# A change to a kernel

A Trainium2 kernel in raw Bass. Each change is traced through the code before it is run; then its result is given, and at the end why.

## The inputs

From the reference program:

~~~python
D_MODEL = 1024
BATCH = 1
SEQ = 128
DEPTH = 1
DEC_BATCH = 1
DEC_SEQ = 512
PAST_LEN = 128
GRID_W = 64
CONV_WIDTH = D_MODEL // 2
DN_HEADS = 4
DN_DK = (D_MODEL // 2) // DN_HEADS
DN_DV = (D_MODEL // 2) // DN_HEADS
DN_KEY = DN_HEADS * DN_DK
DN_VAL = DN_HEADS * DN_DV
CHUNK = 64
D_FF = 2816
N_MOD = 9
EPS = 1e-6
PROJ_DIM = 3 * CONV_WIDTH + 2 * DN_KEY + 2 * DN_VAL + 4 * DN_HEADS
SPLITS = [CONV_WIDTH, 2 * CONV_WIDTH, 3 * CONV_WIDTH,
          3 * CONV_WIDTH + 2 * DN_KEY + DN_VAL,
          3 * CONV_WIDTH + 2 * DN_KEY + 2 * DN_VAL]
kernel_name = "hybrid_conv_gdn_macaron_diffusion_step"
_drawn_inputs = setup_inputs
def setup_inputs(seed: int = 0) -> dict:
    key = jax.random.key(seed)
    ks = jax.random.split(key, 24)
    nrm = lambda k, shape, s: jax.random.normal(k, shape, jnp.float32) * s
    gain = lambda k, shape: 1.0 + 0.02 * jax.random.normal(k, shape, jnp.float32)
    dt = jnp.exp(jax.random.uniform(ks[15], (DEPTH, 2, DN_HEADS), jnp.float32,
                                    np.log(1e-3), np.log(1e-1)))
    return {
        "x_prompt": nrm(ks[0], (BATCH, SEQ, D_MODEL), 1.0),
        "x_sample": nrm(ks[1], (DEC_BATCH, DEC_SEQ, D_MODEL), 1.0),
        "state_dn_fwd": nrm(ks[2], (DEC_BATCH, DEPTH, DN_HEADS, DN_DK, DN_DV), 1.0),
        "state_dn_bwd": nrm(ks[3], (DEC_BATCH, DEPTH, DN_HEADS, DN_DK, DN_DV), 1.0),
        "c": nrm(ks[4], (DEC_BATCH, D_MODEL), 1.0),
        "c_ctx": nrm(ks[5], (D_MODEL,), 1.0),
        "w_ada": nrm(ks[6], (DEPTH, D_MODEL, N_MOD * D_MODEL), 0.5 * D_MODEL ** -0.5),
        "b_ada": nrm(ks[7], (DEPTH, N_MOD * D_MODEL), 0.02),
        "norm_ffn1": gain(ks[8], (DEPTH, D_MODEL)),
        "w_ffn1_in": nrm(ks[9], (DEPTH, D_MODEL, 2 * D_FF), D_MODEL ** -0.5),
        "w_ffn1_out": nrm(ks[10], (DEPTH, D_FF, D_MODEL), D_FF ** -0.5),
        "norm_mix": gain(ks[11], (DEPTH, D_MODEL)),
        "w_mix_in": nrm(ks[12], (DEPTH, D_MODEL, PROJ_DIM), D_MODEL ** -0.5),
        "conv_w": nrm(ks[13], (DEPTH, 3, CONV_WIDTH), 3 ** -0.5),
        "dn_conv_w": nrm(ks[14], (DEPTH, 3, 2 * DN_KEY + DN_VAL), 3 ** -0.5),
        "dn_a_log": jnp.log(jax.random.uniform(ks[16], (DEPTH, 2, DN_HEADS), jnp.float32, 1.0, 16.0)),
        "dn_dt_bias": dt + jnp.log(-jnp.expm1(-dt)),
        "dn_norm": gain(ks[17], (DEPTH, DN_DV)),
        "w_mix_out": nrm(ks[18], (DEPTH, CONV_WIDTH + DN_VAL, D_MODEL), (CONV_WIDTH + DN_VAL) ** -0.5),
        "norm_ffn2": gain(ks[19], (DEPTH, D_MODEL)),
        "w_ffn2_in": nrm(ks[20], (DEPTH, D_MODEL, 2 * D_FF), D_MODEL ** -0.5),
        "w_ffn2_out": nrm(ks[21], (DEPTH, D_FF, D_MODEL), D_FF ** -0.5),
        "norm_final": gain(ks[22], (D_MODEL,)),
    }
def setup_inputs(seed=0):
    import zlib
    import numpy as np
    out = dict(_drawn_inputs(seed))
    spreads = {}
    factors = {'state_dn_bwd': 2.887,
     'norm_ffn1': 8.0,
     'dn_norm': 64.0,
     'norm_ffn2': 21.738,
     'norm_final': 7.935}
    for name, (base, spread) in spreads.items():
        noise = np.random.default_rng([zlib.crc32(name.encode()), seed]).standard_normal(out[name].shape)
        drawn = base * np.exp(spread * noise) if base else spread * noise
        out[name] = __import__('jax').numpy.asarray(drawn.astype(out[name].dtype))
    for name, factor in factors.items():
        out[name] = (out[name] * factor).astype(out[name].dtype)
    return out
~~~

## The kernel

This version passes the check below. Parts that the changes do not touch are left out, as marked.

~~~python
from contextlib import ExitStack
import numpy as np
import concourse.bass as bass
from concourse import mybir
F32 = mybir.dt.float32
F32R = mybir.dt.float32r
BF16 = mybir.dt.bfloat16
ALU = mybir.AluOpType
ACT = mybir.ActivationFunctionType
P = 128
D = 1024
KD = D // P
TP, TS = 128, 512
T = TP + TS
TH = T // 2
NC = T // P
FF = 2816
KF = FF // P
# ... lines 19 to 45 left out
OW = 512
NH = 8
NPL = KF - 2 * NH
OB = ((0, 4, 5, 6, 7), (1, 2, 3, 0, 4))
BX, BY, BZ, BW = (4, 5), (0, 1), (6, 7), (2, 3)
def p_four(k, j):
    return 4 * k + j
def p_left(k, j):
    return 4 * NH + 3 * k + j
def p_right(k, j):
    return 7 * NH + NPL + 2 * k + j
def p_plain(c, r):
    return (7 + 2 * c) * NH + NPL * c + r
# ... lines 59 to 108 left out
def hybrid_layer(nc, x_prompt, x_sample, state_f, state_b, c, c_ctx, w_ada, b_ada, norm1, w1i, w1o, norm_mix,
# ... lines 110 to 112 left out
    with ctx:
        sem = lambda name: ctx.enter_context(nc.semaphore(name))
        place = {"at": 16512}
        def sb(name, shape, dt, at=None):
            size = int(np.prod(shape[1:])) * (2 if dt == BF16 else 4)
            if at is None:
                at = place["at"]
                place["at"] += (size + 31) // 32 * 32
            return nc.alloc_sbuf_tensor_at(name, shape, dt, offset=at)
        x = sb("x", [P, KD, T], F32)
        at_h = place["at"]
        h_hi = sb("h_hi", [P, KD, T + 2], F32R)
        h_lo = sb("h_lo", [P, KD, T + 2], F32R)
        at_g = place["at"]
        place["at"] += 2 * 4 * KF * T
        at_wraw = place["at"]
        w_raw = sb("w_raw", [P, 2, KD * P], F32)
        at_whi = place["at"]
# ... lines 131 to 153 left out
        KB = 1024
# ... lines 155 to 174 left out
        B = 4 * T
# ... lines 176 to 214 left out
        sub = {name: sb("sub_" + name, [P, BS, BS], F32, at=at_g + 32 * B + 1024 * i)
               for i, name in enumerate(("u", "n", "x", "xt", "tmp", "mask"))}
        xx = sb("sub_xx", [P, 2, BS, BS], F32, at=at_ssq)
        neg2, tmp2 = (sb(n, [P, 2, BS, BS], F32, at=at_wraw + 2048 * i) for i, n in enumerate(("sub_n2", "sub_tmp2")))
# ... lines 219 to 224 left out
        spots = [at_g + 40 * B + 2048 * i for i in range(4)] + [at_h + 2048 * i for i in range(18)] + \
# ... lines 226 to 257 left out
        w3_hi = sb("w3_hi", [P, KD * P], F32R, at=at_h + 6 * 4 * (T + 2) + 16)
        w3_lo = sb("w3_lo", [P, KD * P], F32R, at=at_h + 4 * (KD + 6) * (T + 2) + 16)
# ... lines 260 to 263 left out
        yo_lo = sb("yo_lo", [P, 4, T], F32R, at=at_g + 28 * B)
        U1 = [sb(f"U1{a}", [P, OW], F32, at=at_h + 2 * KB * a) for a in range(2)]
        U3 = [sb(f"U3{a}", [P, OW], F32, at=at_h + 4 * KB + 2 * KB * a) for a in range(2)]
        yo = sb("yo", [P, NC, D], F32, at=at_h + 12 * KB)
# ... lines 268 to 276 stand in the diff
        at_x = 16512
        xs = sb("xs", [P, NH, OW], F32, at=at_x)
        xs_lo = sb("xs_lo", [P, NH, OW], F32R, at=at_x)
        gp_hi = sb("gp_hi", [P, NPL, T], F32R, at=at_x)
        at_far = at_g + KF * B
        gs_hi = sb("gs_hi", [P, NH, 4, 2 * P], F32R, at=at_far)
        s4_at = (at_x + 16 * KB, at_far + 32 * KB)
        s4 = [sb(f"s4_{i}", [P, 4, 2 * P], F32, at=at) for i, at in enumerate(s4_at)]
# ... lines 285 to 292 stand in the diff
        g2_lo = sb("g2_lo", [P, KF, T], F32R, at=at_g)
        g2_hi = sb("g2_hi", [P, KF, T], F32R, at=at_g + GB)
        hf = sb("hf", [P, KD, T], F32, at=at_g + 14 * B)
        xn = [sb(f"xn{i}", [P, T], F32, at=at_g + (12 + i) * B) for i in range(2)]
        xb = sb("xb", [P, KD, T], F32, at=at_g + 14 * B)
        d_xb = nc.dram_tensor("d_xb", [KD, P, T], F32).ap()
        d_gate = nc.dram_tensor("d_gate", [2, D], F32).ap()
        d_ws = nc.dram_tensor("d_ws", [4, NH, P, OW], F32).ap()
# ... lines 301 to 304 left out
        V = [{n: twin(f"{n}_{f}", [P, 4, TH], at_g + GB + 2 * VB * i, VB) for i, n in enumerate(names)}
             for f, names in enumerate((("T2", "T1", "T3", "T4"), ("T2", "T3", "T1", "T4")))]
        B11, B21, B22 = (twin(n, [P, 4, TH], at_h + 2 * VB * i, VB) for i, n in enumerate(("B11", "B21", "B22")))
        w_more = sb("w_more", [P, 2, KD * P], F32, at=at_h + 6 * VB)
        w_first = [sb(f"w_first{f}", [P, 2, KD * P], F32, at=at_g + NP[f] * B) for f in range(2)]
        assert 6 * VB + 8 * KD * P <= 2 * 4 * KD * (T + 2)
        at_ring = at_g + GB + 8 * VB
        S2, S3, S1 = (twin(n, [P, HW4], at_ring + 8 * HW4 * i, 4 * HW4) for i, n in enumerate(("S2", "S3", "S1")))
        S4f = sb("S4f", [P, HW4], F32, at=at_ring + 24 * HW4)
        assert 24 * HW4 + 4 * HW4 <= 2 * GB - GB - 8 * VB
        A11, A22 = (twin(n, [P, HW4], at_whi + 8 * HW4 * i, 4 * HW4) for i, n in enumerate(("A11", "A22")))
        A12, S4 = (twin(n, [P, HW4], at_wlo + 8 * HW4 * i, 4 * HW4) for i, n in enumerate(("A12", "S4")))
# ... lines 317 to 348 left out
        sum_rdy, oh_rdy, op_rdy, pr_done = sem("sum_rdy"), sem("oh_rdy"), sem("op_rdy"), sem("pr_done")
# ... lines 350 to 378 left out
        in_sel, st_sel, SEL_ST = pair("in_sel"), sem("st_sel"), 16 * 8
        st_lt, in_lt = sem("st_lt"), sem("in_lt")
        st_qk, in_ke, in_qk = (pair(n) for n in ("st_qk", "in_ke", "in_qk"))
        kg_rdy, qg_rdy, w_mm, wt_rdy, v_mm, vn_rdy, o_mm, o_read, s_mm, s_rdy = (pair(n) for n in (
            "kg_rdy", "qg_rdy", "w_mm", "wt_rdy", "v_mm", "vn_rdy", "o_mm", "o_read", "s_mm", "s_rdy"))
        osq_rdy, oq_rdy, osum, ort_rdy, orr_rdy, oz_rdy, ob_mm, on_rdy, yh_rdy, yl_rdy = (sem(n) for n in (
            "osq_rdy", "oq_rdy", "osum", "ort_rdy", "orr_rdy", "oz_rdy", "ob_mm", "on_rdy", "yh_rdy", "yl_rdy"))
# ... lines 386 to 392 stand in the diff
        ws_in, WS_IN = (in_sum, sem("ws_in")), 16 * 4 * NH
        nf_in, NF_IN = in_id, 16
        inverted, second_done = ((lambda t, i=i: (r_rdy, 6 + 2 * t + i + 1)) for i in range(2))
# ... lines 396 to 398 left out
        g_made = lambda f, i: (gp_rdy, i + (KF * f + 1))
        g_before = lambda f, s: g_made(f, s + (NP[f] - 1 - S0[f]))
        n_rdy, tsum = (lambda f, k: (vsum, 12 * f + k + 1)), (lambda f, n: (vsum, 12 * f + KD + n + 1))
        hf_rdy, th_rdy = (lambda f, k: (vhi, 17 * f + k + 1)), (lambda f, i: (vhi, 17 * f + KD + i + 1))
        tl_rdy = lambda f, i: (vlo, 7 * f + i + 1)
        SA0 = (0, NP[0])
        summed = lambda n: (cp_rdy, 2 * (n // KD) + 2) if n % KD == 0 else (ac_rdy, 14 * (n // KD) + 2 * (n % KD))
# ... lines 406 to 418 stand in the diff
                          view(d_xb[0, 0, P * t + 32 * b:], [[T, 32], [32 * T, D // 32], [1, 32]])).then_inc(in_rows, 16)
        PIECES = ((0, 0, TP, 0, 0), (0, TP, TH, 1, TP), (1, 0, TH, 1, TH))
        def strip_col(n):
# ... lines 422 to 451 left out
        def _(sp):
# ... lines 453 to 465 left out
            def load_half(n, j, col):
                if n >= ADA:
                    sp.wait_ge(ada_mm, n - ADA + 1)
                sp.dma_start(ada_w[:, n % ADA, :].rearrange("p (k f) -> p k f", k=2),
                             ada_v[:, 2 * j:2 * j + 2, col:col + D]).then_inc(ada_in[n % ADA], 16)
# ... lines 471 to 473 left out
            def load_columns(n):
                if n > 1:
                    sp.wait_ge(*summed(n - 2))
                sp.dma_start(raw_at(n)[:, :], ada_v[:, n % KD, (4 + n // KD) * D:(5 + n // KD) * D]
# ... lines 478 to 480 left out
            for j in range(2):
                load_quarter(j, j, D)
            for u in range(2):
                load_w(u, u, w_in_v[0][:, :, u * FF:u * FF + P], KD, wait=False)
            for j in range(2):
                load_quarter(2 + j, j, D + 512)
# ... lines 487 to 492 left out
            for half in range(2):
                for k in range(4):
                    load_ada(8 + 4 * half + k, k, 4 * half + k, 2 * D, 2 * D)
                    if k == 1:
                        for n in ((0, 1), (3,))[half]:
                            load_columns(n)
                load_in(half + 2)
                for n in ((2,), (4, 5, 6))[half]:
# ... lines 501 to 503 left out
            def load_out_columns(u0, src):
                for q in range(3 * KD):
                    k0, k1 = KO[q % 3]
                    load_w(u0 + q, q % 2, src[:, k0:k1, P * (q // 3):P * (q // 3) + P], k1 - k0)
                    if q == 2:
                        sp.wait_ge(op_rdy, 7 * SE[0])
                        sp.wait_ge(pr_done, 7 * SE[0])
# ... lines 511 to 515 left out
            def load_out_rows():
# ... lines 517 to 519 left out
                for n in range(R_ALL):
                    if n == 4:
                        sp.wait_ge(pr_done, LAST + 5)
                    if n == 6:
                        sp.wait_ge(*c12_rdy(SE[1] - 1))
                    if n >= 8:
# ... lines 526 to 532 stand in the diff
                        for j in range(2):
                            sp.dma_start(gb[:, j, :], d_gate[j:j + 1, :].to_broadcast([P, D])).then_inc(in_rows, 16)
                    if n >= 12 and n % 2 == 0 and (n - 12) // 2 < 4 * NC:
                        turned_rows(sp, (n - 12) // 2)
                    if n == p_right(3, 1):
                        sp.dma_start(nf_b[:, :], norm_f.rearrange("(a f) -> a f", a=1).to_broadcast([P, D])
# ... lines 539 to 588 left out
            def prep_store(g):
                i, d = divmod(g, 2)
                n = step(PREPARED[i], d)
                if d == 1 and i % 2 == 0:
                    for e in range(0 if i else 1, 2):
                        sp.wait_ge(ls_rdy, i + e if i else 1)
                        sp.dma_start(lt_view(step(PREPARED[i], e) if e == 0 else NC - PREPARED[i] if i else 0),
                                     LTp[e][:, :, :]).then_inc(st_lt, 16)
# ... lines 597 to 602 left out
            def pack(b):
                if b == 1:
                    sp.wait_ge(u_read, 1)
                sp.wait_ge(st_lt, 16 * (3, NC, NC)[b])
# ... lines 607 to 618 left out
            def load_sel(n):
# ... lines 620 to 622 left out
                for half in range(2):
                    sp.dma_start(sel[:, n % 2, 2 * half:2 * half + 2, :].rearrange("p a (h c) -> p (a h) c", c=BS),
                                 view(d_sel[n // 2, (2 * half * HEADS * chunks_of(n // 2) + n % 2) * P * BS:],
                                      [[BS, P], [chunks_of(n // 2) * P * BS, 2 * HEADS], [1, BS]])
                                 ).then_inc(in_sel[n % 2], 16)
            def load_lt(n):
                if n > 0:
                    sp.wait_ge(*nt_rdy(n - 1, 2))
                sp.wait_ge(st_lt, 16 * NC)
                sp.dma_start(LT[:, :, :], lt_view(n)).then_inc(in_lt, 16)
# ... lines 633 to 687 left out
            def load_ke(n, d):
# ... lines 689 to 691 left out
                sp.dma_start(ke[d][:, :, :], view(d_ke[n, d], [[CW, P], [1, CW]])).then_inc(in_ke[d], 16)
            def load_o(n, d):
# ... lines 694 to 696 left out
                sp.dma_start(QK[d][:, :, :], view(d_qk[n, d], [[CW, P], [1, CW]])).then_inc(in_qk[d], 16)
                if n > 0:
                    sp.dma_start(qg[d][:, :, :], view(d_qg[n, d], [[CW, P], [1, CW]])).then_inc(in_qk[d], 16)
# ... lines 700 to 746 left out
        def _(pe):
            def unit(u, slot, kt, hi, lo, a_slot, start=True, stop=True, k0=0, h_wait=None, wide=True,
# ... lines 749 to 751 left out
                for k in range(kt):
                    if h_wait is not None:
                        pe.wait_ge(*h_wait(k))
                    wh = w_hi[:, slot, k * P:k * P + P]
                    wl = w_lo[:, slot, k * P:k * P + P]
# ... lines 757 to 849 left out
            def first_pair():
                def tile(k, b, units=(0, 1)):
                    for s in units:
                        wh, wl = (w[:, s, k * P:k * P + P] for w in (w_hi, w_lo))
# ... lines 854 to 856 left out
                def first(k, units=(0, 1)):
# ... lines 858 to 888 left out
                for s in range(2):
                    for k in range(4, KD):
                        tile(k, 1, (s,))
                    for k in range(2):
                        wh, wl = (w[:, s, k * P:k * P + P] for w in (w_hi, w_lo))
# ... lines 894 to 912 left out
            def product(s, p, to, w, v, again=False):
                pe.wait_ge(op_rdy, 7 * s + (p + 1))
                for k in range(4):
                    wh, wl = (t[:, k * P:k * P + P] for t in w[0:2])
# ... lines 917 to 919 left out
                last.then_inc(pr_done, 1)
            def seven(f, s, q):
                X, Y, Z, W = xyzw[q]
                T1, T2, T3, T4 = (V[f][n] for n in ("T1", "T2", "T3", "T4"))
                first = isinstance(s, int) and s == S0[f]
                early = isinstance(s, int) and s < S0[f] + 2
                if early:
                    acc_wait(A_OUT[f] // 2 - 2 + (1 if first else 2), 0)
                    pe.wait_ge(*tl_rdy(f, 4 if first else 6))
# ... lines 929 to 934 left out
                if early:
                    acc_wait(A_OUT[f] // 2 - 2 + (1 if first else 2), 1)
# ... lines 937 to 1124 left out
            def w_product(n, d, s_in):
                pe.wait_ge(in_ke[d], 16 * n)
# ... lines 1127 to 1147 left out
            def o_product(n, d, half):
                s_in = s_of(n, d)
                pe.wait_ge(vn_rdy[d], n + 1)
                pe.wait_ge(in_qk[d], 16 * (2 * n + 1))
# ... lines 1152 to 1229 left out
            def pair_tile(k, wait=None, units=(0, 1)):
# ... lines 1231 to 1233 left out
                for s in units:
                    wh, wl = (w[:, s, k * P:k * P + P] for w in (w_hi, w_lo))
                    for n, (w, m) in enumerate(((wh, hi), (wh, lo), (wl, hi))):
# ... lines 1237 to 1241 left out
            def mix_out(j):
                s = 2 if j == 2 else j % 2
                pe.wait_ge(lo_ready, U_MO + j + 1)
                for k in range(KD):
                    hi, lo = (yc_hi, yc_lo) if k < 4 else (yo_hi, yo_lo)
                    wh, wl = (w[:, k * P:k * P + P] for w in ((w3_hi, w3_lo) if j == 2 else (w_hi[:, s], w_lo[:, s])))
                    for n, (w, m) in enumerate(((wh, hi), (wh, lo), (wl, hi))):
# ... lines 1249 to 1278 left out
            unit(U_F2I + 2, 0, KD, h_hi, h_lo, 2)
            acc_wait(A_F2I // 2 + 1, 1)
            unit(U_F2I + 3, 1, KD, h_hi, h_lo, 1)
            for i in range(2, NP[1]):
# ... lines 1283 to 1289 stand in the diff
                return last
            def block_rows(k, i, a, low):
                at = slice(P * a, P * a + P)
                return gs_hi[:, k, i, at], low[:, at]
            def first_tile(k, half):
                return gs_hi[:, k, 3, P * half:P * half + P], g2_lo[:, k + NH * half, 0:P]
            def four(k):
                lows = (g2_lo[:, k, P:3 * P], xs_lo[:, k, 2 * P:4 * P], g2_lo[:, k, 3 * P:5 * P], xs_lo[:, k, 0:2 * P])
                for j, (i, banks) in enumerate(((0, BX), (3, BY), (1, BZ), (2, BW))):
                    p = p_four(k, j)
# ... lines 1300 to 1307 left out
            def left(k):
                p = p_left(k, 0)
# ... lines 1310 to 1327 left out
            def right(k):
                p = p_right(k, 0)
# ... lines 1330 to 1334 left out
                if k % 4 == 0:
                    pe.wait_ge(*rows_of(4 * NH + NPL + k // 4))
# ... lines 1337 to 1340 left out
            def plain(c, t, r, **more):
                at = slice(P * t, P * t + P)
                return stripe(p_plain(c, r), more.pop("bank", OB[c][t]), gp_hi[:, r, at], g2_lo[:, 2 * NH + r, at], **more)
            for ready in (c11_rdy, u2_rdy, c21_rdy, c12_rdy):
                pe.wait_ge(*ready(SE[1] - 2))
# ... lines 1346 to 1349 left out
            for r in range(NPL):
                pe.wait_ge(*lo_of(p_plain(0, r)))
                pe.wait_ge(*rows_of(4 * NH + r))
                for t in range(NC):
                    last = plain(0, t, r, stop=r == NPL - 1)
                    if r == NPL - 1 and t < NC - 1:
# ... lines 1356 to 1359 left out
            for r in range(2):
                pe.wait_ge(*lo_of(p_plain(1, r)))
# ... lines 1362 to 1366 left out
            for r in (2, 3):
                pe.wait_ge(*lo_of(p_plain(1, r)))
                for t in range(2):
                    plain(1, t, r)
            pe.wait_ge(*lo_of(p_plain(1, NPL - 1)))
            for t in range(NC - 1):
                for r in range(4 if t < 2 else 2, NPL):
# ... lines 1374 to 1376 left out
            for part in range(2):
                for r in range(2, NPL):
                    last = plain(1, NC - 1, r, bank=6 + part, start=r == 2, stop=r == NPL - 1,
                                 f0=OW // 2 * part, f1=OW // 2 * part + OW // 2)
                last.then_inc(oc_done, 1)
        @block.scalar
        def _(act):
# ... lines 1384 to 1407 left out
            nc.scalar.activation(vec[:, :], ps[0][:, 0:NROWS], ACT.Copy).then_inc(vec_rdy, 1)
            nc.scalar.activation(bada[:, :], ps[0][:, P:P + 9 * KD], ACT.Copy).then_inc(vec_rdy, 1)
# ... lines 1410 to 1420 left out
            def ada_out(n, width, dst=ada_r):
# ... lines 1422 to 1424 left out
                nc.scalar.activation(dst[:, 0:width], adap[:, 0:width], ACT.Copy).then_inc(ada_row, 1)
# ... lines 1426 to 1429 left out
            def spread_out(m):
                act.wait_ge(sum_mm, 2 * m + 1)
                nc.scalar.activation(rinv[:, 0:4 * P], ps[4][:, :], ACT.Copy)
                nc.scalar.activation(rinv[:, 4 * P:T], ps[5][:, 0:P], ACT.Copy).then_inc(r_rdy, 1)
# ... lines 1434 to 1445 left out
            nc.scalar.activation(rms[:, :], rms[:, :], ACT.Sqrt, bias=eps[:, :], scale=1.0 / D).then_inc(rt_rdy, 1)
# ... lines 1447 to 1474 left out
            def part_hi(f, i, v, src):
                if i < 4:
                    act.wait_ge(*tsum(f, i))
                nc.scalar.activation(v[0][:, :, :], src, ACT.Copy).then_inc(vhi, 1)
# ... lines 1479 to 1493 left out
            def operand_hi(s, p, w, src):
                nc.scalar.activation(w[0][:, :], src, ACT.Copy).then_inc(oh_rdy, 1)
# ... lines 1496 to 1511 left out
            def seven(f, s, q, prep=True, before_c11=lambda: None):
                X, Y, Z, W = xyzw[q]
                first = isinstance(s, int) and s == S0[f]
                if not first:
                    act.wait_ge(*c12_rdy(s - 1))
                    nc.scalar.activation(c12, c12, ACT.Silu).then_inc(act_ev, 1)
                act.wait_ge(pr_done, 7 * s + 1)
                if not first:
                    act.wait_ge(*u2_rdy(s - 1))
                nc.scalar.activation(p1, X, ACT.Copy).then_inc(act_ev, 1)
                hi_last(f, s, q, ((mm_done, U_OUT[f]),) * 2 if first else ((pr_done, 7 * s - 1), (pr_done, 7 * s)))
                if first:
                    part_hi(f, 5, B21, hf[:, 4:KD, 0:TH])
                    part_hi(f, 6, B22, hf[:, 4:KD, TH:T])
                    for i in range(2):
                        act.wait_ge(*tl_rdy(f, 4))
                        nc.scalar.activation(B11[i][:, :, :], b11_g[i][:, :, :].bitcast(F32), ACT.Copy).then_inc(vhi, 1)
                if prep:
                    hi_a11(f, s + 1, 1 - q, (pr_done, 7 * s + 1))
                before_c11()
                act.wait_ge(pr_done, 7 * s + 5)
                act.wait_ge(*g_before(f, s))
                nc.scalar.activation(c11, X, ACT.Silu).then_inc(act_ev, 1)
                if prep:
                    hi_four(f, s + 1, 1 - q, (pr_done, 7 * s + 5))
            def halve_hi(f, k):
                last = 7 * (SE[f] - 1)
                act.wait_ge(pr_done, last + (6 if k >= 12 else ((2, 4, 3), (2, 3, 4))[f][k // 4]))
                if k >= 20:
                    act.wait_ge(op_rdy, 7 * SE[f])
                act.wait_ge(*g_made(f, k))
                nc.scalar.activation(g2_hi[:, k, :], g32[:, k, :], ACT.Copy).then_inc(gh_rdy, 1)
# ... lines 1544 to 1579 stand in the diff
                out_hi(0)
# ... lines 1581 to 1588 stand in the diff
                tail(f)
                hi_a11(f, S0[f], 0, (mm_done, U_OUT[f] - 1))
                gate_in(NP[f] - 1, A_IN[f], SA0[f])
                hi_four(f, S0[f], 0, (mm_done, U_OUT[f] - 1))
# ... lines 1593 to 1600 left out
                def out_early():
                    act.wait_ge(pr_done, 7 * SE[f] - 6)
# ... lines 1603 to 1608 left out
                act.wait_ge(pr_done, 7 * SE[f] - 1)
# ... lines 1610 to 1616 left out
                for k in range(17, KF):
                    halve_hi(f, k)
            def column_first(c):
# ... lines 1620 to 1622 left out
                elif c < 3:
                    act.wait_ge(pr_done, 7 * SE[0])
# ... lines 1625 to 1627 left out
                for i in range(2):
                    nc.scalar.activation(acc_of(c)[:, i, :], raw_at(KD * c)[:, :], ACT.Copy, scale=silu_c[:, 0, i:i + 1]
# ... lines 1630 to 1677 left out
            def tok(t):
                act.wait_ge(tok_tr, 2 * t + 1)
                if t == 0:
                    act.wait_ge(st_lt, 16 * NC)
                    for d in range(2):
                        act.wait_ge(st_qk[d], 16 * (3 * NC - 2))
                nc.scalar.activation(ktok[:, t, :], ps[4 if t < 2 else 1][:, :], ACT.Copy).then_inc(tok_evA, 1)
            def x_out(n, m):
# ... lines 1686 to 1688 left out
                nc.scalar.activation(flat(Xm), ps[6 if n == 0 and m < 2 else 3][:, :], ACT.Copy).then_inc(xm_rdy, 1)
            def t_out(n, m):
                act.wait_ge(tt_mm, 2 * n + m + 1)
                nc.scalar.activation(flat(Tm), ps[0][:, :], ACT.Copy).then_inc(t_rdy, 1)
# ... lines 1693 to 1703 left out
            for n in range(28):
# ... lines 1705 to 1723 left out
                if n == 9:
                    act.wait_ge(k_mm, 1)
                    nc.scalar.activation(krow[:, :], ps[4][0:NC * HEADS, 0:P], ACT.Copy).then_inc(st_rdy, 1)
                if n == GATE0 + 6:
                    act.wait_ge(gsum, 2)
                    nc.scalar.activation(grow[:, :], ps[6][0:2 * NC * HEADS, 0:P], ACT.Copy).then_inc(act_g, 1)
# ... lines 1730 to 1792 left out
            def w_out(n):
                act.wait_ge(rc_rdy, 2 * n + 2)
                for d in range(2):
# ... lines 1796 to 1798 left out
                    nc.scalar.activation(flat(W[d])[p0:p0 + 64], flat(rc_of(n, 1))[p0:p0 + 64], ACT.Copy).then_inc(wc_rdy, 1)
            def o_out(n, d):
                act.wait_ge(o_mm[1 if n == 0 else d], n + 1)
                nc.scalar.activation(ot[:, :, chunk(n, d) * P:chunk(n, d) * P + P], ps[4 * d + 2][:, :].rearrange(
                    "p (h j) -> p h j", h=HEADS), ACT.Copy).then_inc(o_read[d], 1)
            def first_state(d):
                act.wait_ge(s_mm[d], 1)
                nc.scalar.activation(flat(Sb[d]), ps[4 * d + 1][:, :], ACT.Copy).then_inc(s_rdy[d], 1)
# ... lines 1807 to 1812 left out
            for n in range(-1, NC):
# ... lines 1814 to 1847 left out
                if n in (1, 2):
                    act.wait_ge(y_rdy, 4)
                    for k in (2 * n - 2, 2 * n - 1):
                        nc.scalar.activation(yc_hi[:, k, :], yc[:, k, :], ACT.Copy).then_inc(yh_rdy, 1)
                if n == 0:
# ... lines 1853 to 1855 left out
                    for d, out in enumerate((s_out_f, s_out_b)):
                        act.wait_ge(s_rdy[d], 1)
                        act.dma_start(out[0, 0].rearrange("h k v -> k h v"), Sb[d][:, :, :]).then_inc(out_done, 16)
            for i, (d, seen) in enumerate(((0, NC - 1), (1, NC - 2), (0, NC), (1, NC - 1))):
# ... lines 1860 to 1864 left out
            nc.scalar.activation(w3_hi[:, :], w_raw[:, 0, :], ACT.Copy).then_inc(hi_ready, 1)
# ... lines 1866 to 1869 left out
            for i in range(NC):
                c0 = ODONE[i]
                act.wait_ge(on_rdy, i + 1)
                nc.scalar.activation(yo_hi[:, :, c0 * P:c0 * P + P], ot[:, :, c0 * P:c0 * P + P], ACT.Copy
# ... lines 1874 to 1899 left out
            def row_sum(c, t):
# ... lines 1901 to 1904 left out
                nc.scalar.activation((sa, pn)[n % 2][:, 0:OW], yo[:, t, OW * c:OW * c + OW], ACT.Square,
                                     accum_out=rs[:, n:n + 1]).then_inc(sq_rdy, 1)
            def half_sum(i):
# ... lines 1908 to 1910 left out
                at = OW + OW // 2 * i
                nc.scalar.activation((sa, pn)[n % 2][:, 0:OW // 2], yo[:, NC - 1, at:at + OW // 2], ACT.Square,
                                     accum_out=rs[:, n:n + 1]).then_inc(sq_rdy, 1)
            def last_root():
                act.wait_ge(yn_rdy, NC + 2)
                act.wait_ge(sq_rdy, NC + 2 * KD + 2 * NC + 1)
# ... lines 1917 to 1923 stand in the diff
            def first_half(t):
                act.wait_ge(*inverted(t))
                act.wait_ge(yn_rdy, t + 1)
# ... lines 1927 to 1969 stand in the diff
                if t > 0:
                    first_half(t - 1)
            half_sum(0)
# ... lines 1973 to 1977 left out
        def _(dve):
# ... lines 1979 to 2069 left out
            def gate_first(f, i):
# ... lines 2071 to 2074 left out
                dve.wait_ge(*g_made(f, i))
            def unit_scaled(f, i, a_slot):
                dve.wait_ge(mm_done, U_IN[f] + i + 1)
                half = a_slot % 2
# ... lines 2079 to 2117 left out
            def seven(f, s, q, prep=True, before_c21=lambda: None):
                X, Y, Z, W = xyzw[q]
                raw = raw_of(f, s, q)
                first = isinstance(s, int) and s == S0[f]
                if not first:
                    dve.wait_ge(pr_done, 7 * s)
# ... lines 2124 to 2126 left out
                if not first:
                    gate_pair(f, s - 1)
                dve.wait_ge(pr_done, 7 * s + 2)
                dve.wait_ge(*p1_rdy(s))
                if first:
# ... lines 2132 to 2136 left out
                dve.wait_ge(pr_done, 7 * s + 3)
                dve.wait_ge(*u2_rdy(s))
                if not first:
                    dve.wait_ge(*c22_rdy(s - 1))
                nc.vector.tensor_tensor(u3, u2, Z, ALU.add).then_inc(dve_ev, 1)
                if first:
                    part_lo(f, 5, B21, block(1, 0))
                operand_lo(s, 6, S4, S4f[:, :])
                dve.wait_ge(pr_done, 7 * s + 4)
# ... lines 2146 to 2148 left out
                if first:
                    part_lo(f, 6, B22, block(1, 1))
                if prep:
                    sums_of(f, s + 1, 1 - q, (pr_done, 7 * s + 4))
# ... lines 2153 to 2155 left out
                dve.wait_ge(pr_done, 7 * s + 6)
# ... lines 2157 to 2160 left out
            def halve_lo(f, k):
                dve.wait_ge(gh_rdy, KF * f + k + 1)
                nc.vector.tensor_tensor(g2_lo[:, k, :], g32[:, k, :], g2_hi[:, k, :].bitcast(F32), ALU.subtract
                                        ).then_inc(g_rdy, 1)
            def g_lo(i):
                dve.wait_ge(gh_rdy, KF + i + 1)
# ... lines 2167 to 2182 left out
                elif i < 4 * NH + NPL:
                    r = i - 4 * NH
                    hi, dst, src = gp_hi[:, r, :], g2_lo[:, 2 * NH + r, :], g32[:, 2 * NH + r, :]
                else:
                    b = i - 4 * NH - NPL
# ... lines 2188 to 2197 stand in the diff
                top, low = slice(2 * step, 2 * step + 2), slice(NH + 2 * step, NH + 2 * step + 2)
                a11, a21, a22 = g32[:, top, P:3 * P], g32[:, top, 3 * P:5 * P], g32[:, low, 3 * P:5 * P]
                s1, s2 = xs[:, top, 0:2 * P], xs[:, top, 2 * P:4 * P]
                made = PS + (4 * step if step < 2 else 8 + 3 * (step - 2))
                if part == 0:
                    dve.wait_ge(*g_made(1, NH + 2 * step + 1))
# ... lines 2204 to 2219 left out
            def rows_start_lo():
                out_lo(1)
                dve.wait_ge(pr_done, 7 * SE[1])
# ... lines 2223 to 2228 left out
            def strassen(f):
# ... lines 2230 to 2282 left out
                def out_early():
                    halve_lo(f, 0)
                    halve_lo(f, 1)
                    dve.wait_ge(pr_done, 7 * SE[f] - 2)
# ... lines 2287 to 2290 left out
                dve.wait_ge(pr_done, 7 * SE[f])
# ... lines 2292 to 2440 left out
            def prepare(i, d):
# ... lines 2442 to 2444 left out
                if i > 0:
                    if d == 0 and i % 2 == 0:
                        dve.wait_ge(st_lt, 16 * (i - 1))
# ... lines 2448 to 2463 left out
            def sub_start(b):
# ... lines 2465 to 2469 left out
                half = P // 2
                nc.vector.tensor_tensor(neg[0:half, :, :], u[0:half, :, :], mask[0:half, :, :], ALU.mult)
                nc.vector.tensor_tensor(neg[half:P, :, :], u[half:P, :, :].rearrange("p a b -> p b a"),
                                        mask[half:P, :, :], ALU.mult).then_inc(u_read, 1)
# ... lines 2474 to 2482 left out
            def both_start():
                dve.wait_ge(pk_in, 64 * 3)
                dve.wait_ge(lo_ready, U_MI + 27)
                mask, half = sub["mask"], P // 2
# ... lines 2487 to 2506 left out
            def tok(t):
                dve.wait_ge(tok_tr, 2 * t + 2)
                if t == 0:
                    dve.wait_ge(st_lt, 16 * NC)
# ... lines 2511 to 2781 left out
            def residual_rows(c, t):
# ... lines 2783 to 2785 left out
                if last:
                    dve.wait_ge(*mm_of(p_plain(c, 1 if c else NPL - 1)))
# ... lines 2788 to 2800 left out
            def fold(a):
                nc.vector.tensor_tensor(U3[a][:, :], U3[a][:, :], gb[:, 1, OW:], ALU.mult).then_inc(pf_rdy, 1)
                dve.wait_ge(pf_rdy, PF + 2 * a + 3)
                nc.vector.tensor_tensor(yo[:, 3 + a, OW:], yo[:, 3 + a, OW:], U3[a][:, :], ALU.add).then_inc(pf_rdy, 1)
            def gained_half(t):
                dve.wait_ge(nf_in, NF_IN + 16)
                dve.wait_ge(sq_rdy, NC + 2 * KD + t + 1)
                nc.vector.tensor_tensor(yo[:, t, 0:OW], yo[:, t, 0:OW], nf_b[:, 0:OW], ALU.mult).then_inc(yn_rdy, 1)
# ... lines 2809 to 2820 left out
            def second_half(t):
                dve.wait_ge(*inverted(t))
                nc.vector.scalar_tensor_tensor(out=yo[:, t, OW:], in0=yo[:, t, OW:], scalar=rfin[:, t:t + 1],
                                               in1=nf_b[:, OW:], op0=ALU.mult, op1=ALU.mult).then_inc(r_rdy, 1)
            def combine(out, a, one, two, op, step, *ready):
                dve.wait_ge(*ready)
# ... lines 2827 to 2874 left out
            for r in range(NPL):
# ... lines 2876 to 2880 left out
                if r == NPL - 1:
                    dve.wait_ge(sq_rdy, NC + 2 * KD + NC)
                    nc.vector.tensor_scalar(rb[:, :], rs[:, 0:NC], 1.0 / D, EPS, ALU.mult, ALU.add).then_inc(yn_rdy, 1)
# ... lines 2884 to 2893 left out
            nc.vector.scalar_tensor_tensor(out=rb[:, NC - 1:], in0=rs[:, 2 * NC - 1:2 * NC], scalar=1.0 / D,
                                           in1=rb[:, NC - 1:], op0=ALU.mult, op1=ALU.add).then_inc(yn_rdy, 1)
# ... lines 2896 to 2899 left out
        def _(pool):
# ... lines 2901 to 2915 left out
            def weight_sums(i):
                ks = (2 * i, 2 * i + 1)
                ready, n = ws_in[i % 2], 16 * 16 * (i // 2)
                def added(j, k, row, c):
                    pool.dma_start(d_ws[j, k], w_out_p[:, row, OW * c:OW * c + OW], accum_op=ALU.add).then_inc(ready, 16)
                for k in ks:
                    for j in (0, 2):
                        pool.dma_start(d_ws[j, k], w_out_p[:, k, OW:D]).then_inc(ready, 16)
                pool.wait_ge(ready, n + 16 * 4)
# ... lines 2925 to 2927 left out
                pool.wait_ge(ready, n + 16 * 8)
                for k in ks:
                    pool.dma_start(d_ws[1, k], d_ws[0, k]).then_inc(ready, 16)
                pool.wait_ge(ready, n + 16 * 10)
                for k in ks:
                    added(1, k, k, 0)
                pool.wait_ge(ready, n + 16 * 12)
                for k in ks:
                    pool.dma_start(d_ws[3, k], d_ws[1, k]).then_inc(ready, 16)
                pool.wait_ge(ready, n + 16 * 14)
                for k in ks:
                    added(3, k, NH + k, 0)
                pool.wait_ge(ready, n + 16 * 16)
            for i in range(NH // 2):
                pool.wait_ge(pr_done, 7 * (4 * i) + 7)
# ... lines 2943 to 2959 left out
            def mask(n, m):
                i = 3 * n + m
                if m == 0:
                    pool.wait_ge(in_lt, 16 * (n + 1))
# ... lines 2964 to 2978 left out
            for n in range(NC):
# ... lines 2980 to 2985 left out
                pool.wait_ge(in_sel[n % 2], 32 * (n // 2 + 1))
# ... lines 2987 to 3041 left out
~~~

## The check

Each version is built for the chip and then run in the instruction-level simulator with its race detector on. The run must end, and the outputs must be finite and agree with the reference within bounds. A version can fail by a data race, a semaphore race, a deadlock, NaN or inf, wrong values, a read of memory that it has not written, or a refusal by the build. The simulator fills memory that was never written with NaN and refuses most reads of bytes that still belong to an earlier tile.

## Change 1, to the kernel above

~~~diff
--- before.py
+++ after.py
@@ -268,9 +268,12 @@
         gb = sb("gb", [P, 2, D], F32, at=at_h + 32 * KB)
         assert 40 * KB <= 2 * 4 * KD * (T + 2)
         at_rinv = at_ssq - 2592
-        w_raws = [sb(f"w_row{i}", [P, OW], F32, at=at) for i, at in enumerate(
-            [at_wraw + 2 * KB * i for i in range(4)] + [at_h + 8 * KB, at_h + 10 * KB, at_rinv, at_rinv + 2 * KB])]
-        ring_hi = [sb(f"ring_hi{i}", [P, OW], F32R, at=at_whi + 2 * KB * i) for i in range(4)]
+        ring_at = [at_whi, at_whi + 4 * KB, at_g + KF * B + 36 * KB, at_g + KF * B + 40 * KB]
+        pair_hi = [sb(f"pair_hi{i}", [P, 2 * OW], F32R, at=at) for i, at in enumerate(ring_at)]
+        pair_raw = [sb(f"pair_raw{i}", [P, 2 * OW], F32, at=at)
+                    for i, at in enumerate((at_wraw, at_wraw + 4 * KB, at_h + 8 * KB, at_rinv))]
+        half = lambda pairs, i: pairs[i // 2][:, OW * (i % 2):OW * (i % 2) + OW]
+        ring_hi, w_raws = ([half(pairs, i) for i in range(8)] for pairs in (pair_hi, pair_raw))
         ring_lo = [sb(f"ring_lo{i}", [P, OW], F32R, at=at_wlo + 2 * KB * i) for i in range(4)]
         rs, rb, rfin = (sb(n, [P, w], F32, at=at_rinv + 4 * KB + 64 * i)
                         for i, (n, w) in enumerate((("rs", 2 * NC + 1), ("rb", NC), ("rfin", NC))))
@@ -285,8 +288,8 @@
         s4_lo = [sb(f"s4_lo{i}", [P, 4, 2 * P], F32R, at=at) for i, at in enumerate(s4_at)]
         t2_at = lambda k: at_far + KF * B - 2 * KB * (k + 1)
         moved = [sb(f"moved{i}", [P, OW], F32, at=t2_at(i)) for i in range(2)]
-        nf_b = sb("nf_b", [P, D], F32, at=t2_at(7))
-        assert s4_at[1] + 4 * KB <= t2_at(7) and 4 * NPL * T <= 16 * KB
+        nf_b = sb("nf_b", [P, D], F32, at=t2_at(3))
+        assert s4_at[1] + 4 * KB <= ring_at[2] and ring_at[3] + 4 * KB <= t2_at(3) and 4 * NPL * T <= 16 * KB
         HW4 = 4 * P
         GB = KF * B
         g32 = sb("g32", [P, KF, T], F32, at=at_g)
@@ -386,7 +389,7 @@
         xt_rdy, st_rows, in_rows = (sem(n) for n in ("xt_rdy", "st_rows", "in_rows"))
         oc_done, yn_rdy, y_lo, out_done = (sem(n) for n in ("oc_done", "yn_rdy", "y_lo", "out_done"))
         out_read, out_added = ((lambda n, i=i: (x_upd, 2 * KD + 2 * n + i + 1)) for i in range(2))
-        fr_in, FR_IN = in_ke + in_qk + in_sel + [in_lt, st_lt], (64, 64, 144, 144, 96, 64, 80, 80)
+        fr_in, FR_IN = in_ke + in_qk, (64, 64, 144, 144)
         (fo_mm, FO_MM), (fo_hi, FO_HI), (fo_rdy, FO_RDY) = (x_mm, 15), (xm_rdy, 15), (t_rdy, 10)
         (fp_rdy, FP), (fe_rdy, FE), (pf_rdy, PF), (ps_rdy, PS) = (
             (re_rdy, 10), (rc_rdy, 10), (eq_rdy, 10), (e_rdy, 10))
@@ -406,13 +409,11 @@
         SUMS_AT = tuple((j, b) for j in range(1, 7) for b, m in enumerate((2, 2, 1) if j == 6 else (1, 1 if j in (2, 5) else 2, 2)) for _ in range(m))
         slot_of = {n: SUMS_AT[7 * (n // KD - 1) + max(n % KD - 1, 0) - (1 if n % KD == 0 and n > KD else 0)]
                    for n in range(KD, 5 * KD)}
-        raw_in = lambda n: (fr_in[n % 8], FR_IN[n % 8] + 16 * (n // 8) + 16)
+        raw_in = lambda q: (fr_in[q % 4], FR_IN[q % 4] + 32 * (q // 4) + 32)
         lo_of, mm_of = (lambda p: (fo_rdy, FO_RDY + p + 1)), (lambda p: (fo_mm, FO_MM + p + 1))
         rows_of = lambda i: (g_rdy, KF + i + 1)
         s_made = lambda k: (ps_rdy, PS + (4 * (k // 2) + 3 if k < 4 else 8 + 3 * (k // 2 - 2) + 3))
         LAST = 7 * (SE[1] - 1)
-        def operand(p):
-            return w_raws[p % 8], raw_in(p)
         def turned_rows(eng, i):
             t, b = divmod(i, 4)
             eng.dma_start(yo[32 * b:32 * b + 32, t, :].rearrange("p (c j) -> p c j", j=32),
@@ -526,7 +527,7 @@
                         sp.wait_ge(*lo_of(n - 8))
                     row, c, made = w_block(n)
                     src = w_out_v[1][:, row, OW * c:OW * c + OW] if made is None else d_ws[made, row]
-                    sp.dma_start(w_raws[n % 8][:, :], src).then_inc(fr_in[n % 8], 16)
+                    sp.dma_start(w_raws[n % 8][:, :], src).then_inc(fr_in[n // 2 % 4], 16)
                     if n == 10:
                         sp.wait_ge(pr_done, 7 * SE[1])
                         sp.wait_ge(op_rdy, 7 * SE[1])
@@ -1283,7 +1284,7 @@
                 swiglu_in(i, U_F2I, A_F2I)
             strassen(1)
             def stripe(p, bank, gh, gl, start=False, stop=False, f0=0, f1=OW):
-                wh, wl = (w[p % 4][:, f0:f1] for w in (ring_hi, ring_lo))
+                wh, wl = ring_hi[p % 8][:, f0:f1], ring_lo[p % 4][:, f0:f1]
                 for n, (g, w) in enumerate(((gh, wh), (gl, wh), (gh, wl))):
                     last = pe.matmul(ps[bank][:, 0:f1 - f0], g, w, start=start and n == 0, stop=stop and n == 2,
                                      skip_group_check=True)
@@ -1544,36 +1545,38 @@
             def g_hi(i):
                 if i < 2 * NH:
                     k = i // 2
-                    act.wait_ge(pr_done, LAST + (2, 2, 3, 3, 3, 4, 4, 6)[k])
-                    act.wait_ge(*s_made(k))
+                    if i % 2 == 0:
+                        act.wait_ge(pr_done, LAST + (2, 2, 3, 3, 3, 4, 4, 6)[k])
+                        if k % 2 == 0:
+                            act.wait_ge(*s_made(k))
                     dst = gs_hi[:, k, 2 * (i % 2):2 * (i % 2) + 2, :].rearrange("p a t -> p (a t)")
                     src = g32[:, k, P:5 * P] if i % 2 == 0 else xs[:, k, :]
                 elif i < 4 * NH:
                     k = i // 2 - NH
-                    act.wait_ge(*mm_of(p_four(k, 3)))
                     if i % 2 == 0:
+                        act.wait_ge(*mm_of(p_four(k, 3)))
                         dst, src = gs_hi[:, k, 0:2, :].rearrange("p a t -> p (a t)"), g32[:, NH + k, P:5 * P]
                     else:
                         dst = gs_hi[:, k, 3, :].rearrange("p (a t) -> p a t", a=2)
                         src = g32[:, k:k + NH + 1:NH, 0:P]
                 elif i < 4 * NH + NPL:
                     r = i - 4 * NH
-                    act.wait_ge(*mm_of(p_four(NH - 1, 3)))
-                    act.wait_ge(*g_made(1, 2 * NH + r))
+                    if r == 0:
+                        act.wait_ge(*mm_of(p_four(NH - 1, 3)))
+                        act.wait_ge(*g_made(1, KF - 1))
                     dst, src = gp_hi[:, r, :], g32[:, 2 * NH + r, :]
                 else:
                     b = i - 4 * NH - NPL
                     act.wait_ge(ps_rdy, PS + (8 if b == 0 else 15))
                     dst, src = gs_hi[:, 4 * b:4 * b + 4, 2, :], s4[b][:, :, :]
                 nc.scalar.activation(dst, src, ACT.Copy).then_inc(gh_rdy, 1)
-            def out_hi(p):
-                src, ready = operand(p)
-                act.wait_ge(*ready)
-                if p > 3:
-                    act.wait_ge(*mm_of(p - 4))
+            def out_hi(q):
+                act.wait_ge(*raw_in(q))
+                if q > 3:
+                    act.wait_ge(*mm_of(2 * q - 7))
                 else:
-                    act.wait_ge(pr_done, LAST + (1, 1, 6, 6)[p])
-                nc.scalar.activation(ring_hi[p % 4][:, :], src[:, :], ACT.Copy).then_inc(fo_hi, 1)
+                    act.wait_ge(pr_done, LAST + (1, 6, 6, 6)[q])
+                nc.scalar.activation(pair_hi[q % 4][:, :], pair_raw[q % 4][:, :], ACT.Copy).then_inc(fo_hi, 1)
             def rows_early_hi():
                 g_hi(0)
                 g_hi(1)
@@ -1581,8 +1584,7 @@
                 g_hi(2)
                 g_hi(3)
             def rows_start_hi():
-                for p in (1, 2, 3):
-                    out_hi(p)
+                out_hi(1)
                 act.wait_ge(*c12_rdy(SE[1] - 1))
                 nc.scalar.activation(c12, c12, ACT.Silu).then_inc(act_ev, 1)
             def strassen(f):
@@ -1917,7 +1919,8 @@
                 nc.scalar.activation(rfin[:, NC - 1:], rs[:, 2 * NC:], ACT.Sqrt, bias=rb[:, NC - 1:], scale=1.0 / D
                                      ).then_inc(rt_rdy, 1)
             def row_root(t):
-                act.wait_ge(yn_rdy, NC + 1)
+                if t == 0:
+                    act.wait_ge(yn_rdy, NC + 1)
                 act.wait_ge(sq_rdy, NC + 2 * KD + NC + t + 1)
                 nc.scalar.activation(rfin[:, t:t + 1], rs[:, NC + t:NC + t + 1], ACT.Sqrt, bias=rb[:, t:t + 1],
                                      scale=1.0 / D).then_inc(rt_rdy, 1)
@@ -1927,43 +1930,37 @@
                 nc.scalar.activation(yo[:, t, 0:OW], yo[:, t, 0:OW], ACT.Copy, scale=rfin[:, t:t + 1]).then_inc(y_lo, 1)
             nc.scalar.activation(rfin[:, 0:1], eps[:, :], ACT.Sqrt)
             for k in range(NH - 1):
-                p = p_four(k + 1, 0)
-                out_hi(p)
-                out_hi(p + 1)
+                out_hi(2 * k + 2)
                 if k < NH - 2:
                     g_hi(2 * k + 4)
-                out_hi(p + 2)
-                if k < NH - 2:
                     g_hi(2 * k + 5)
-                out_hi(p + 3)
+                out_hi(2 * k + 3)
             for i in range(4):
                 g_hi(2 * NH + i)
             for a in range(2):
                 act.wait_ge(*mm_of(p_four(NH - 1, 0)))
                 nc.scalar.activation(U1[a][:, :], ps[BX[a]][:, :], ACT.Copy).then_inc(fp_rdy, 1)
-            for j in range(3):
-                out_hi(p_left(0, j))
-            for k in range(1, NH):
-                out_hi(p_left(k, 0))
-                if k < NH - 1:
-                    g_hi(2 * NH + 2 * k + 2)
-                out_hi(p_left(k, 1))
-                if k < NH - 1:
-                    g_hi(2 * NH + 2 * k + 3)
-                out_hi(p_left(k, 2))
-            for r in range(NPL):
+            first = p_left(0, 0) // 2
+            out_hi(first)
+            out_hi(first + 1)
+            g_hi(2 * NH + 4)
+            g_hi(2 * NH + 5)
+            for m in range(2 * NH - 6):
+                g_hi(2 * NH + 6 + m)
+                out_hi(first + 2 + m)
+            for r in range(0, NPL, 2):
                 g_hi(4 * NH + r)
-                out_hi(p_plain(0, r))
+                g_hi(4 * NH + r + 1)
+                out_hi(p_plain(0, r) // 2)
             for b in range(2):
-                out_hi(p_right(0, b))
+                out_hi(p_right(b, 0) // 2)
                 g_hi(4 * NH + NPL + b)
-            for k in range(1, NH):
-                for j in range(2):
-                    out_hi(p_right(k, j))
+            for k in range(2, NH):
+                out_hi(p_right(k, 0) // 2)
                 if k > 2 and k - 3 < NC:
                     row_sum(0, k - 3)
-            for r in range(NPL):
-                out_hi(p_plain(1, r))
+            for r in range(0, NPL, 2):
+                out_hi(p_plain(1, r) // 2)
             for t in range(NC - 1):
                 row_sum(1, t)
                 row_root(t)
@@ -2188,10 +2185,12 @@
                     hi, dst, src = gs_hi[:, 4 * b:4 * b + 4, 2, :], s4_lo[b][:, :, :], s4[b][:, :, :]
                 nc.vector.tensor_tensor(dst, src, hi.bitcast(F32), ALU.subtract).then_inc(g_rdy, 1)
             def out_lo(p):
-                dve.wait_ge(fo_hi, FO_HI + p + 1)
+                dve.wait_ge(fo_hi, FO_HI + p // 2 + 1)
                 if p < 4:
                     dve.wait_ge(pr_done, LAST + (5, 5, 7, 7)[p])
-                nc.vector.tensor_tensor(ring_lo[p % 4][:, :], operand(p)[0][:, :], ring_hi[p % 4][:, :].bitcast(F32),
+                else:
+                    dve.wait_ge(*mm_of(p - 4))
+                nc.vector.tensor_tensor(ring_lo[p % 4][:, :], w_raws[p % 8][:, :], ring_hi[p % 8][:, :].bitcast(F32),
                                         ALU.subtract).then_inc(fo_rdy, 1)
             def s_sums(i):
                 step, part = divmod(i, 2)
~~~

### Trace

1. Hunks in order.
- H1: `w_raws` become halves of four `pair_raw` tensors. `ring_hi` grows from 4 to 8 halves of four `pair_hi`. The two new pairs lie at `at_far`+36 KB and +40 KB.
- H2: `nf_b` moves from `t2_at(7)` to `t2_at(3)`, with a new assert.
- H3: `fr_in` goes from 8 semaphores to `in_ke + in_qk`.
- H4: `raw_in` is indexed by pair q, 32 per round.
- H5: `operand` is removed.
- H6: load n increments `fr_in[n // 2 % 4]`.
- H7: `stripe` reads `ring_hi[p % 8]`.
- H8: `g_hi` drops waits. `out_hi(q)` copies a whole pair, with new waits.
- H9: `rows_start_hi` calls only `out_hi(1)`.
- H10: `row_root` waits on `yn_rdy` only at t=0.
- H11: the ScalarE order is rewritten in pairs.
- H12: `out_lo` waits on `fo_hi` by pair and gains `mm_of(p - 4)`.

2. Layout. B=2560, KF·B=56320.
- Offsets from `at_far`: `gs_hi` 0 to 32768, `s4[1]` to 36864, `pair_hi2` 36864 to 40960, `pair_hi3` 40960 to 45056.
- `t2_at(3)` = 56320−8192 = 48128, so `nf_b` spans 48128 to 52224. `moved1` starts at 52224.
- 36864≤36864 and 45056≤48128, so the assert holds and nothing grows.
- `pair_raw` covers the same bytes as the old eight slots. `pair_raw3` ends at `at_rinv`+4 KB, where `rs` starts.
- The operands stay SBUF, F32 into F32R, on ScalarE.

3. Earlier tenants of the new bytes. `at_far` = `at_g+GB`. `V` takes 8·VB, and `at_ring` follows.
- VB is not printed. A twin half of [P,4,320] fp32 is 5120 bytes, so 8·VB=40960 if VB has that size.
- Then `pair_hi2` lies in the last `V` twin, T4 (30720 to 40960), and `pair_hi3` is `S2` (40960 to 45056).
- The first writes are `out_hi(2)` and `out_hi(3)`, in the loop after `rows_start_hi`. They wait only for `pr_done` LAST+6 directly.
- Is T4 or S2 read by the seventh product? `rows_start_hi` has `act.wait_ge(*c12_rdy(SE[1] - 1))` before its last activation, and the DVE waits `pr_done, 7 * SE[1]` in `rows_start_lo`. The old `nf_b` at `t2_at(7)` = 39936 shows part of these bytes, 39936 to 44032, free later.
- `operand_lo(s, 6, S4, S4f)` names S4 as the weight operand of product index 6. The moving operand of that product is left out, as is `c12_rdy`. The printed lines show no conflict here.
- `nf_b` loads at n=`p_right(3, 1)`=69, long after `pr_done, 7 * SE[1]` at n=10.

4. Semaphore counts on `fr_in`. Loads n=0,1 go to `fr_in[0]`, 2,3 to `[1]`, 4,5 to `[2]`, 6,7 to `[3]`, and 8,9 to `[0]` again.
- `raw_in(0)` = 64+32 = 96, and `raw_in(4)` = 128. The last pair: R_ALL = `p_plain(1,5)`+1 = 72+6+6 = 84, so q=41 waits on `fr_in[1]` at 64+320+32, after 11 pairs. The counts match.
- The Trainium skill, "DMA: Bandwidth & Descriptors", warns that a later DMA's increments can fill a wait when DMAs share a semaphore. Here the wait takes the full 32 of both loads.
- Can load 8 add to `fr_in[0]` before the wait for 96 passes? It waits `lo_of(0)`. That needs `out_lo(0)`, which needs `fo_hi` 1, which needs `out_hi(0)`, which has passed the wait.
- Load 9 waits `lo_of(1)` by the same chain. No wait is placed at the half value.
- The bases 64 and 144 keep their semaphores. `in_sel`, `in_lt` and `st_lt` simply stop being reused.

5. Reuse of raw slots. Load n overwrites half n%8 after `lo_of(n-8)`. `out_lo(n-8)` read that half and had waited `fo_hi` for pair (n−8)//2, so the ScalarE read is complete too.
- New: `out_hi(2)` needs load 5 and `out_hi(3)` needs load 7. Their waits, `pr_done` LAST+5 and `c12_rdy`, do not depend on those copies.

6. Reuse of `pair_hi`. `out_hi(q)` overwrites halves of stripes 2q−8 and 2q−7.
- q=4 waits `mm_of(1)`, q=20 waits `mm_of(33)`, q=41 waits `mm_of(75)`.
- The Trainium skill, "PSUM — Partial Sum Buffer", states that matmuls start and complete in program order, so stripe 2q−8 is done as well.
- The DVE reader `out_lo(2q-7)` precedes the matmul through `lo_of`, as printed in the loops that call `plain`. The waits inside `four`, `left` and `right` are left out.
- For q<4, q=0 waits LAST+1, covering old p=0,1. q=1 waits LAST+6, covering old p=2,3.

7. Reuse of `ring_lo[p % 4]`. The old guard came through `out_hi`'s `mm_of(p - 4)`. It is now written directly in `out_lo`, which closes the write against stripe p−4.

8. Order of the `fo_hi` increments must be q ascending.
- Early: q=0, then 1. The k loop gives 2 to 15.
- `first`=16 gives 16, 17, then m=0..9 gives 18 to 27, covering p up to 55 = `p_left(7,2)`.
- `p_plain(0,r)`=56,58,60 gives 28 to 30. `p_right(b,0)`=62,64 gives 31, 32. k=2..7 gives 33 to 38. `p_plain(1,·)`=78,80,82 gives 39 to 41.
- That is 42 contiguous increments.
- `g_hi` order: 0 to 3, 4 to 15, 16 to 19, 20, 21, 22 to 31, 32 to 37, 38, 39. All 40 appear, ascending.
- `row_sum(0, k-3)` still runs for k=3..7.

9. Dropped `g_hi` waits. All are waits on the same ScalarE queue, so a passed wait holds for later instructions.
- Odd i follows even i of the same k directly.
- `s_made(k)` is equal for k=0,1 (PS+3), 2,3 (PS+7), 4,5 (PS+11), 6,7 (PS+14), so the wait at even k serves k+1.
- In the plain branch, `g_made(1, KF - 1)` is the largest value and covers r=0..5.
- `row_root(0)` runs first and carries the `yn_rdy` wait for t=1..3.

10. Deadlock from the reordering?
- `out_hi(2k+2)` waits `mm_of(4k-3)`, which is in `four(k-1)`. It also needs load 4k+5, which waits `lo_of(4k-3)`. Both depend only on earlier copies.
- `g_hi(2k+4)` and `g_hi(2k+5)` now precede `out_hi(2k+3)`. They wait on `pr_done` and `s_made` only, with values no later than before.
- In the left phase, `g_hi(16+2j)` waits `mm_of(p_four(j,3))` ≤ 31, whose pairs ≤15 are already issued.
- `g_hi` calls come earlier relative to `out_hi` than before: `g_hi(22)` precedes q=18 (p=36,37), where it used to follow p=38. They wait on nothing from `left`.
- `g_hi(32)` waits `mm_of(31)` and `g_made`, both long past.
- `g_hi(38)` follows p=63 and `g_hi(39)` follows p=65, one or two stripes later than before. q=32 waits `mm_of(57)` and load 65 waits `lo_of(57)`, neither of which needs rows 38 or 39.
- `row_sum(0,0)` follows q=34 (p=68,69), the same position as before.
- The DVE order of `g_lo` against `out_lo` is left out. Pairs straddling `left` groups need loads one ahead, gated eight back, so no cycle shows.

11. Earlier `g_hi` writes. `g_hi(33)` writes `gp_hi` under the r=0 wait. The left-phase writes to `gs_hi[:, k]` keep `mm_of(p_four(k, 3))`, which closes them against `four(k)`'s reads.

12. Weighing. Counts, increment order and slot reuse close on printed lines. The riskiest new access is the first write of `pair_hi2` and `pair_hi3` over the `V` and `S2` bytes. It is guarded by `pr_done, LAST + (1, 6, 6, 6)[q]` and by the preceding `c12_rdy(SE[1] - 1)` wait, and the operands of the last product are not printed. The printed lines show no fault, so a pass is forecast, with a data race there as the main alternative.

Verdict before the run: it passes the check (chance of passing: 70 in 100).

### Result

The version passed the check. It also gave the right result on a Trainium2 chip.

## Why change 1 passed

A near version read memory that it had not written, or went out of bounds:

~~~text
RuntimeError: Attempt to read data for sbuf tensor pair_raw0_213 (id: 170) accessed memory that's potentially conflicting with
  - w_row0_193 (line 121, 
~~~

From that version to this one:

~~~diff
--- before.py
+++ after.py
@@ -269,11 +269,10 @@
         assert 40 * KB <= 2 * 4 * KD * (T + 2)
         at_rinv = at_ssq - 2592
-        w_raws = [sb(f"w_row{i}", [P, OW], F32, at=at) for i, at in enumerate(
-            [at_wraw + 2 * KB * i for i in range(4)] + [at_h + 8 * KB, at_h + 10 * KB, at_rinv, at_rinv + 2 * KB])]
         ring_at = [at_whi, at_whi + 4 * KB, at_g + KF * B + 36 * KB, at_g + KF * B + 40 * KB]
-        ring_hi = [sb(f"ring_hi{i}", [P, OW], F32R, at=ring_at[i // 2] + 2 * KB * (i % 2)) for i in range(8)]
         pair_hi = [sb(f"pair_hi{i}", [P, 2 * OW], F32R, at=at) for i, at in enumerate(ring_at)]
         pair_raw = [sb(f"pair_raw{i}", [P, 2 * OW], F32, at=at)
                     for i, at in enumerate((at_wraw, at_wraw + 4 * KB, at_h + 8 * KB, at_rinv))]
+        half = lambda pairs, i: pairs[i // 2][:, OW * (i % 2):OW * (i % 2) + OW]
+        ring_hi, w_raws = ([half(pairs, i) for i in range(8)] for pairs in (pair_hi, pair_raw))
         ring_lo = [sb(f"ring_lo{i}", [P, OW], F32R, at=at_wlo + 2 * KB * i) for i in range(4)]
         rs, rb, rfin = (sb(n, [P, w], F32, at=at_rinv + 4 * KB + 64 * i)
@@ -1549,5 +1548,6 @@
                     if i % 2 == 0:
                         act.wait_ge(pr_done, LAST + (2, 2, 3, 3, 3, 4, 4, 6)[k])
-                        act.wait_ge(*s_made(k))
+                        if k % 2 == 0:
+                            act.wait_ge(*s_made(k))
                     dst = gs_hi[:, k, 2 * (i % 2):2 * (i % 2) + 2, :].rearrange("p a t -> p (a t)")
                     src = g32[:, k, P:5 * P] if i % 2 == 0 else xs[:, k, :]
@@ -1920,5 +1920,6 @@
                                      ).then_inc(rt_rdy, 1)
             def row_root(t):
-                act.wait_ge(yn_rdy, NC + 1)
+                if t == 0:
+                    act.wait_ge(yn_rdy, NC + 1)
                 act.wait_ge(sq_rdy, NC + 2 * KD + NC + t + 1)
                 nc.scalar.activation(rfin[:, t:t + 1], rs[:, NC + t:NC + t + 1], ACT.Sqrt, bias=rb[:, t:t + 1],
~~~

The change holds because each weight slot has one tensor name for both its writers and its readers. The line `ring_hi, w_raws = ([half(pairs, i) for i in range(8)] for pairs in (pair_hi, pair_raw))` makes the slots slices of the pair tensors. The load into `w_raws[n % 8][:, :]` therefore writes `pair_raw` itself, which `out_hi` reads whole once `raw_in(q)` has counted the 32 of both loads.

The near version kept `w_row{i}` as separate tensors over the same bytes. The loads wrote `w_row0` and `w_row1`, and `out_hi(0)` read `pair_raw0`, under whose name nothing had been written. The message names that pair: `pair_raw0_213` against `w_row0_193`. Its separate `ring_hi{i}` tensors, written as `pair_hi`, would likely be refused the same way (not run). In the starting kernel `w_row` was safe because the load, `out_hi` and `out_lo` all used that one name.

The rule comes from the check and the message: the simulator refuses most reads of bytes that belong to another tensor. The addresses are equal in both versions, so the near version's fault is likely the checker's alone; it was not run on a chip.

On ordering, the added `dve.wait_ge(*mm_of(p - 4))` keeps the four `ring_lo` slots safe, now that `out_hi` waits only for `mm_of(2 * q - 7)`.

The trace in hindsight. Steps 4 to 8 decided the pass, and their counts hold on recount. No step tested under which name the `pair_raw` bytes are written. Step 1 only noted the halves, and step 2 compared bytes.

False steps, all harmless:
- Step 3, "wait only for `pr_done` LAST+6": `out_hi` first waits `raw_in(q)`.
- Step 9, "follows even i of the same k directly": for i=22 to 31 an `out_hi` lies between.
- Step 10, "`g_hi` calls come earlier relative to `out_hi` than before": in the left phase this holds for i=21 to 26 only. `g_hi(27)` and `g_hi(28)` keep their place, and `g_hi(29)` to `g_hi(31)` come later: `g_hi(31)` followed p=51 and now follows p=53. The copy of p=53, q=26, waits for `mm_of(45)`, in `left(4)`, and load 53 for `lo_of(45)`; neither needs those rows.

Step 3 guessed VB=5120. Steps 3, 6 and 10 leaned on left-out lines. The run reported no race on `pair_hi2` and `pair_hi3` and no deadlock, and the chip result was right.

To carry over. When slots are merged into a wider tensor placed by address over the same bytes, check that the loads write through slices of the tensor that the wide read names. The simulator refuses most reads of bytes last written under another tensor's name.
